# A change to a kernel

A Trainium2 kernel in Tile for eight cores. Each change is traced through the code before it is run; then its result is given, and at the end why.

## The inputs

From the reference program:

~~~python
D_MODEL = 1024
BATCH = 1
SEQ = 256
DEPTH = 2
N_META = 16
CHUNK = 128
PAD = CHUNK
ROPE_THETA = 10000.0
EPS = 1e-6
LB_FLOOR = 1e-30
RET_HEADS = 4
RET_DK = 128
RET_DV = 256
HG_HEADS = 8
HG_DK = 128
HG_DV = 128
DA_HEADS = 8
DA_DH = 64
DA_DV = 2 * DA_DH
N_BRANCH = 3
BRANCH_WIDTH = 1024
D_FF = 2816
CONV_W = 3
Q_BLOCK = 128
MASK_VALUE = -1e30
RET_QK_W = RET_HEADS * RET_DK
RET_V_W = RET_HEADS * RET_DV
HG_K_W = HG_HEADS * HG_DK
HG_V_W = HG_HEADS * HG_DV
DA_QK_W = DA_HEADS * 2 * DA_DH
DA_V_W = DA_HEADS * DA_DV
IN_SPLITS = (RET_QK_W, RET_QK_W, RET_V_W, RET_V_W, HG_K_W, HG_K_W, HG_V_W, HG_V_W, DA_QK_W, DA_QK_W, DA_V_W, N_BRANCH * D_MODEL)
IN_WIDTH = sum(IN_SPLITS)
F32 = jnp.float32
kernel_name = 'hybrid_retention_hgrn2_diffattn_block'
_drawn_inputs = setup_float32
def setup_float32(seed: int = 0) -> dict:
    key = jax.random.key(0)
    ks = jax.random.split(key, 16)
    def nrm(k, shape, scale):
        return jax.random.normal(k, shape, F32) * scale
    return {
        'x': nrm(ks[0], (BATCH, SEQ, D_MODEL), 1.0),
        'meta': nrm(ks[1], (N_META, D_MODEL), 1.0),
        'norm_mix_g': 1.0 + nrm(ks[2], (DEPTH, D_MODEL), 0.02),
        'w_in': nrm(ks[3], (DEPTH, D_MODEL, IN_WIDTH), D_MODEL ** -0.5),
        'w_branch': nrm(ks[4], (DEPTH, N_BRANCH, BRANCH_WIDTH, D_MODEL), BRANCH_WIDTH ** -0.5),
        'w_out': nrm(ks[5], (DEPTH, D_MODEL, D_MODEL), D_MODEL ** -0.5),
        'hg_lb': nrm(ks[6], (DEPTH, HG_K_W), 0.1),
        'da_lambda': nrm(ks[7], (DEPTH, 4, DA_DH), 0.1),
        'da_subln_g': 1.0 + nrm(ks[8], (DEPTH, DA_DV), 0.02),
        'norm_ffn_g': 1.0 + nrm(ks[9], (DEPTH, D_MODEL), 0.02),
        'w_ffn_in': nrm(ks[10], (DEPTH, D_MODEL, 2 * D_FF), D_MODEL ** -0.5),
        'ffn_conv_w': nrm(ks[11], (DEPTH, CONV_W, 2 * D_FF), CONV_W ** -0.5),
        'ffn_conv_b': nrm(ks[12], (DEPTH, 2 * D_FF), 0.01),
        'w_ffn_out': nrm(ks[13], (DEPTH, D_FF, D_MODEL), D_FF ** -0.5),
        'norm_final_g': 1.0 + nrm(ks[14], (D_MODEL,), 0.02),
    }
def setup_float32(seed=0):
    import zlib
    import numpy as np
    out = dict(_drawn_inputs(seed))
    spreads = {}
    factors = {'da_subln_g': 4.753,
     'norm_ffn_g': 2.723,
     'ffn_conv_b': 5.683,
     'norm_final_g': 8.311,
     'hg_lb': 8.0}
    for name, (base, spread) in spreads.items():
        noise = np.random.default_rng([zlib.crc32(name.encode()), seed]).standard_normal(out[name].shape)
        drawn = base * np.exp(spread * noise) if base else spread * noise
        out[name] = __import__('jax').numpy.asarray(drawn.astype(out[name].dtype))
    for name, factor in factors.items():
        out[name] = (out[name] * factor).astype(out[name].dtype)
    return out
def setup_inputs():
    return {k: jnp.asarray(v).astype(jnp.bfloat16) for k, v in setup_float32(0).items()}
~~~

## The kernel

This version passes the check below. Parts that the changes do not touch are left out, as marked.

~~~python
import contextlib
import math
import numpy as np
import concourse.bass as bass
from concourse import mybir
T = 272
NM = 16
TILES = [(0, 128), (128, 128), (256, 16)]
LEV = [1, 2, 4, 8, 16, 32, 64, 128, 256]
AX = ("core_a", "core_b", "hbm")
BF = mybir.dt.bfloat16
F32 = mybir.dt.float32
AF = mybir.ActivationFunctionType
OP = mybir.AluOpType
AXL = mybir.AxisListType
def input_shard_spec():
    return {
        "w_branch": (None, None, None, AX),
        "w_out": (None, None, AX),
        "w_ffn_out": (None, None, AX),
        "hg_lb": (None, AX),
    }
def _constants():
# ... lines 24 to 51 left out
    mats = np.stack([ident, perm(128), perm(64), causal], 1).astype(bf)
# ... lines 53 to 60 left out
    hm = np.tile(m, (4, 1, 1)).astype(bf)
# ... lines 62 to 74 left out
    def __init__(self, rec, kind, shape, dt, name):
        self.rec, self.kind, self.shape, self.dt, self.name = rec, kind, shape, dt, name
        self.real = None
        self.log = []
        self.uses = 0
        self.slot = None
    def __getitem__(self, idx):
        return View(self, (("idx", idx),), _box(self.shape, idx))
class View:
    def __init__(self, buf, chain, box):
        self.buf, self.chain, self.box = buf, chain, box
    def __getitem__(self, idx):
        return View(self.buf, self.chain + (("idx", idx),), self.box)
    def _m(self, name, *a, **k):
        return View(self.buf, self.chain + ((name, a, k),), self.box)
    def rearrange(self, *a, **k):
        return self._m("rearrange", *a, **k)
    def unsqueeze(self, *a, **k):
        return self._m("unsqueeze", *a, **k)
    def broadcast_to(self, *a, **k):
        return self._m("broadcast_to", *a, **k)
    def real(self):
        x = self.buf.real
        for c in self.chain:
            x = x[c[1]] if c[0] == "idx" else getattr(x, c[0])(*c[1], **c[2])
        return x
# ... lines 101 to 113 left out
def _hit(a, b):
    return all(x[0] < y[1] and y[0] < x[1] for x, y in zip(a, b))
def _res(x):
    return x.real() if isinstance(x, View) else x
class Op:
    __slots__ = ("alts", "preds", "succs", "bufs", "prio", "fin", "n", "lat", "bias", "dma", "pre", "pace")
WR = ("out", "accum_out")
class Rec:
    def __init__(self, engines, cap, filler):
        self.eng, self.cap, self.filler = engines, cap, filler
        self.ops, self.group = [], None
        self.slots = {}
    def buf(self, kind, shape, dt, name):
        return Buf(self, kind, list(shape), dt, name)
    def op(self, alts, reads, writes, lat=60, bias=0):
        o = Op()
        o.dma, o.pre, o.pace = 0, 0, False
        o.alts, o.preds, o.succs, o.bufs, o.n, o.lat, o.bias = alts, set(), [], set(), len(self.ops), lat, bias
        for wr, vs in ((False, reads), (True, writes)):
            for v in vs:
                if not isinstance(v, View):
                    continue
                for p, box, pw in v.buf.log:
                    if (pw or wr) and p is not o and _hit(box, v.box):
                        o.preds.add(p)
        for wr, vs in ((False, reads), (True, writes)):
            for v in vs:
                if isinstance(v, View):
                    v.buf.log.append((o, v.box, wr))
                    o.bufs.add(v.buf)
        for b in o.bufs:
            b.uses += 1
        self.ops.append(o)
        return o
    def dma_op(self, eng, run, reads, writes, cost, bias, issue=420, pre=1100):
        o = self.op([(eng, issue, run)], reads, writes, lat=pre + cost + 300, bias=bias)
        o.dma, o.pre, o.pace = cost, pre, eng == "SY" and cost > 500
        return o
    def _split(self, a, kw):
        r, w = [], []
        for i, x in enumerate(a):
            (w if i == 0 else r).append(x)
        for k, x in kw.items():
            (w if k in WR else r).append(x)
        return r, w
# ... lines 159 to 182 left out
    def begin(self):
        self.group = []
    def end(self):
        g, self.group = self.group, None
        r, w, c = [], [], 0
        for spec, meth, a, kw, cost in g:
            r1, w1 = self._split(a, kw)
            r += r1
            w += w1
            c += cost
        def run():
            for spec, meth, a, kw, cost in g:
                i = self._issue(spec, meth, a, kw)
            return i
        self.op([(g[0][0], c, run)], r, w)
    def plan(self, quiet=()):
        ops, cap = self.ops, self.cap
# ... lines 200 to 211 left out
        dma, end = 0.0, 0.0
# ... lines 213 to 293 left out
    def emit(self, plan, alloc, pace):
        pools = {k: [alloc(k, i) for i in range(n)] for k, n in self.cap.items()}
        last = {}
        for o, e, fn, nf, slots, after in plan:
            for b, i in slots:
                t = pools[b.kind][i]
                b.real = t[b.dt] if isinstance(t, dict) else t
            if nf:
                self.filler(nf)
            inst = fn()
            last[o] = inst
            if after is not None and last.get(after) is not None:
                pace(inst, last[after])
def kernel(tc, ins, outs):
    nc = tc.nc
    cos_sin_h, mats_h, hm_h, dec_h = _constants()
    cs_d = nc.inline_tensor(cos_sin_h, name="cs_c")
    mats_d = nc.inline_tensor(mats_h, name="mats_c")
    hm_d = nc.inline_tensor(hm_h, name="hm_c")
    dec_d = nc.inline_tensor(dec_h, name="dec_c")
    groups = [list(range(8))]
    with contextlib.ExitStack() as es:
        cp = es.enter_context(tc.sbuf_pool(name="const", bufs=1))
        pp = es.enter_context(tc.psum_pool(name="ps", bufs=1))
        pid = nc.sync.partition_id()
        nc.scalar.preload_act_table_set("natural_log_exp_and_others")
        NPS, NTF, NTB = 7, 12, 15
        fil = pp.tile([128, 512], F32, name="fil")
        fil_src = cp.tile([128, 512], BF, name="fil_src")
        nc.vector.memset(fil_src[:], 0.0)
        def filler(n):
            for _ in range(n):
                nc.tensor.matmul(fil[:, 0:T], lhsT=fil_src[:, 0:128], rhs=fil_src[:, 0:T], start=True, stop=True)
        R = Rec({"PE": nc.tensor, "V": nc.vector, "S": nc.scalar, "G": nc.gpsimd, "SY": nc.sync},
                {"ps": NPS, "tf": NTF, "tb": NTB}, filler)
        def alloc(kind, i):
            if kind == "ps":
                t = pp.tile([128, 512], F32, name=f"ps{i}")
                return {F32: t, BF: t[:].bitcast(BF)}
            return cp.tile([128, T], F32 if kind == "tf" else BF, name=f"{kind}{i}")
        def D(shape, dt, name):
            b = R.buf(None, shape, dt, name)
            b.real = cp.tile(list(shape), dt, name=name)
            return b
        def tf():
            return R.buf("tf", (128, T), F32, "tf")
        def tb():
            return R.buf("tb", (128, T), BF, "tb")
        def ps(dt=F32):
            return R.buf("ps", (128, 512 if dt == F32 else 1024), dt, "ps")
        def tt(out, a, b, op, n=T, fast=False, eng="V"):
            c = (70 + (0.52 if fast else 1.04) * n, 90 + 2.1 * n)
            R(eng, "tensor_tensor", out=out, in0=a, in1=b, op=op, cost=tuple(c[0] if x == "V" else c[1] for x in eng.split("|")))
        def ts(out, a, s1, op0, s2=None, op1=None, n=T, eng="V"):
            kw = dict(out=out, in0=a, scalar1=s1, scalar2=s2, op0=op0)
            if op1 is not None:
                kw["op1"] = op1
            R(eng, "tensor_scalar", cost=tuple(70 + 0.52 * n if x == "V" else 120 + 2.7 * n for x in eng.split("|")), **kw)
        def stt(out, a, s, b, op0, op1, n=T):
            R("V", "scalar_tensor_tensor", out=out, in0=a, scalar=s, in1=b, op0=op0, op1=op1, cost=80 + 1.04 * n)
        def act(out, a, f, n=T, **kw):
            R("S", "activation", out, a, f, cost=100 + 0.83 * n + 90 * len(kw), **kw)
        def copy(out, a, n=T, eng="V|S"):
            R(eng, "copy", out=out, in_=a, cost=tuple(70 + 1.04 * n if x == "V" else 100 + 0.83 * n for x in eng.split("|")))
        def mm(out, lhsT, rhs, start, stop, n=T, **kw):
            R("PE", "matmul", out, lhsT=lhsT, rhs=rhs, start=start, stop=stop, skip_group_check=True,
              cost=max(26, 0.5 * n), **kw)
        def tr(out, a, idn, n=128):
            R("PE", "transpose", out, a, idn, cost=max(30, 0.5 * n))
        def memset(x, v, eng="V", n=T):
            R(eng, "memset", x, v, cost=60 + 0.5 * n)
        def dma(out, src, cost=1500, eng="SY", bias=0):
            def run():
                return R.eng[eng].dma_start(out=_res(out), in_=_res(src() if callable(src) else src))
            R.dma_op(eng, run, [src], [out], cost, bias)
        x0, x1, x2 = (D((128, 1024), BF, f"x{i}") for i in range(3))
        mats = D((128, 4, 128), BF, "mats")
        sm = D((96, 128), BF, "sm")
# ... lines 372 to 375 left out
        cvr = D((16, 384), BF, "cvr")
        Hx = D((128, 8, T), BF, "Hx")
        hown = D((128, T), BF, "hown")
        gfin = x2
        ident, causal = mats[:, 0, :], mats[:, 3, :]
        Go = [D((128, 8, T), BF, f"go{n}") for n in range(3)]
        Gy = D((128, 8, T), BF, "gy")
        Gh1 = D((128, 8, T), BF, "gh1")
        Ga = [D((128 if i < 2 else 96, 8, T), BF, f"ga{i}") for i in range(3)]
        Gh = D((128, 8, T), BF, "gh")
        Gf = D((128, 8, 2, 128), BF, "gf")
        shared = [g.real[:] for g in (*Go, Gy, Gh1, *Ga, Gh, Gf)]
        xin = ins["x"][0]
        dma(x0[0:16, :], ins["meta"][:, :], 100, "S")
        dma(x0[16:128, :], xin[0:112, :], 700)
        dma(x1[:, :], xin[112:240, :], 800, "S")
        dma(x2[0:16, :], xin[240:256, :], 100)
        dma(mats[:], mats_d[:, :, :], 400, "S")
        memset(sm[:], 0.0)
        dma(sm[0:16, :], ins["norm_mix_g"][:, :].rearrange("l (k p) -> (l k) p", p=128), 50)
        dma(sm[16:32, :], ins["norm_ffn_g"][:, :].rearrange("l (k p) -> (l k) p", p=128), 50, "S")
        dma(sm[32:34, :], ins["hg_lb"][:, :], 50, "S")
        dma(sm[34:36, :], ins["da_subln_g"][:, :], 50, "S")
        wbuf = {}
        for nm in ("hgf", "hgq", "daq", "dak", "req", "rek", "hgg", "reg", "mg0", "mg1", "mg2"):
            wbuf[nm] = D((128, 8, 128), BF, f"w_{nm}")
        wbuf["v"] = D((128, 8, 512), BF, "w_v")
        wbuf["f"] = D((128, 2, 8, 352), BF, "w_f")
        W = [dict(wbuf) for _ in range(2)]
        for l in range(2):
# ... lines 406 to 408 left out
        def load_win(l):
            wi = ins["w_in"][l]
            def piece(dst, off):
                dma(dst, lambda: wi[:, bass.ds(off(), 128)].rearrange("(k p) n -> p k n", p=128), 1456)
            base = {"hgf": 4096, "hgq": 3072, "daq": 7168, "dak": 8192, "hgg": 6144, "reg": 2048,
                    "mg0": 10240, "mg1": 11264, "mg2": 12288}
            for nm in ("hgf", "hgq", "daq", "dak"):
                piece(W[l][nm][:], lambda b=base[nm]: pid * 128 + b)
            wv = W[l]["v"]
            piece(wv[:, :, 0:128], lambda: pid * 128 + 5120)
            piece(wv[:, :, 128:256], lambda: pid * 128 + 9216)
            piece(wv[:, :, 256:384], lambda: pid * 128 + 1024)
            piece(wv[:, :, 384:512], lambda: (pid // 2) * 256 + 1152 - (pid % 2) * 128)
            piece(W[l]["req"][:], lambda: (pid // 2) * 128)
            piece(W[l]["rek"][:], lambda: (pid // 2) * 128 + 512)
            for nm in ("hgg", "reg", "mg0", "mg1", "mg2"):
                piece(W[l][nm][:], lambda b=base[nm]: pid * 128 + b)
        def load_rest(l):
            for n in (1, 2, 0):
                dma(W[l]["b"][:, n], ins["w_branch"][l, n].rearrange("(p k) n -> p k n", k=8), 800)
            dma(W[l]["o"][:], ins["w_out"][l].rearrange("(p k) n -> p k n", k=8), 800)
            src = ins["w_ffn_out"][l].rearrange("(r c) n -> c r n", c=352)
            for i, n in ((0, 128), (1, 128), (2, 96)):
                dma(W[l]["2"][0:n, i], src[128 * i:128 * i + n], 1456 * n // 128)
        def load_wf(l):
            for h in range(2):
                dma(W[l]["f"][:, h], lambda h=h: ins["w_ffn_in"][l, :, bass.ds(pid * 352 + 2816 * h, 352)].rearrange(
                    "(k p) n -> p k n", p=128), 2200)
        load_win(0)
        dma(cs[:], cs_d[:, :, :], 900, "S")
        dma(hm[:], hm_d[:, :, :], 200, "S")
        dma(lamt[:], ins["da_lambda"][:, :, :].partition_broadcast(128), 400, "S")
        dma(dec[:], lambda: dec_d[bass.ds(pid // 2, 1)].rearrange("a p q -> (a p) q"), 400)
        memset(cvr[:], 0.0)
        for l in range(2):
            for h in range(2):
                dma(cvr[(l * 2 + h) * 3:(l * 2 + h) * 3 + 3, 0:352],
                    lambda l=l, h=h: ins["ffn_conv_w"][l, :, bass.ds(pid * 352 + 2816 * h, 352)], 50)
                dma(cvr[12 + l * 2 + h:13 + l * 2 + h, 0:352],
                    lambda l=l, h=h: ins["ffn_conv_b"][l:l + 1, bass.ds(pid * 352 + 2816 * h, 352)], 50)
        load_rest(0)
        load_wf(0)
        ones_bf = D((128, 128), BF, "ones_bf")
        memset(ones_bf[:], 1.0)
        ones_f = D((128, T), F32, "ones_f")
        memset(ones_f[:], 1.0)
        epsb = D((128, 1), F32, "epsb")
        memset(epsb[:], 1e-6)
        vt = [D((128, 512), BF, f"vt{j}") for j in range(3)]
        ret_at = D((128, 432), BF, "ret_at")
        wt = D((128, 432), BF, "wt")
        hD = D((128, 3, 128), BF, "hD")
# ... lines 461 to 474 left out
                    tr(p[:, 128 * k:128 * k + n], xt[0:n, 128 * kk:128 * kk + 128], mats[0:n, 0, 0:n])
                R.end()
                copy(Hx[:, 4 * hf:4 * hf + 4, o:o + n], p[:, 0:512].rearrange("p (k t) -> p k t", k=4)[:, :, 0:n], 4 * n)
        dma(hown[:], lambda: Hx.real[:, bass.ds(pid, 1), :].rearrange("p a t -> p (a t)"), 100)
        R.ops[-1].preds.update(p for p, b, w in Hx.log if w)
        smT = D((128, 96), F32, "smT")
        p = ps(BF)
        tr(p[:, 0:96], sm[:, :], mats[0:96, 0, 0:96])
# ... lines 483 to 505 left out
        R("V", "tensor_reduce", out=ls[:], in_=lp[:].rearrange("p a b c -> p (a b) c"), axis=AXL.X, op=OP.add, cost=340)
# ... lines 507 to 511 left out
        cvT = D((128, 3, 16), F32, "cvT")
# ... lines 513 to 519 left out
        def build_diag(l):
            for h in range(2):
                for i in range(3):
                    for j in range(3):
                        c = (l * 2 + h) * 3 + j
                        ts(dg[l][:, h * 3 + i, j, :], ident, cvT[:, i, c:c + 1], OP.mult, n=128, eng="V|G")
        coll = es.enter_context(tc.collective(replica_groups=groups, shared_outs=shared, sems=18))
        sem_it = iter(coll.sems)
        def bcast(dst, src, pat="R p f -> S p R f", cost=1547, **sizes):
            def run():
                sem = next(sem_it)
                inc = coll.remote_dma_broadcast_einops(_res(dst), _res(src), remote_sem=sem, repeat=pat,
                                                       sizes=sizes or None)
                coll.wait_inc(sem, inc, acquire=[_res(dst)])
            R.dma_op("G", run, [src], [dst], cost, 0, issue=60, pre=300)
        PERM = "R (a b) f -> S (R a) b f"
        def norm_in(H, gcol, want_col):
            Hg, sq = D_Hg, D_sq
            pss = ps()
            for k in range(8):
                ts(Hg[:, k], H[:, k], smT[:, gcol + k:gcol + k + 1], OP.mult)
            for c in range(4):
                R("S", "square", out=sq[:, 2 * c:2 * c + 2], in_=H[:, 2 * c:2 * c + 2], cost=550)
            for c in range(4):
                R.begin()
                for k in (2 * c, 2 * c + 1):
                    mm(pss[:, :T], ones_bf[:], sq[:, k], k == 0, k == 7)
                R.end()
            lnr = tf()
            act(lnr[:], pss[:, :T], AF.Ln, scale=1.0 / 1024, bias=epsb[:])
            r = D_r
            act(r[:], lnr[:], AF.Exp, scale=-0.5)
            rc = None
            if want_col:
                pc = ps()
                R.begin()
                for j, (o, n) in enumerate(TILES):
                    mm(pc[0:n, j:j + 1], r[0:1, o:o + n], ones_f[0:1, 0:1], True, True, 128)
                R.end()
                rc = D_rc
                copy(rc[:, 0:2], pc[:, 0:2], 2)
                copy(rc[0:16, 2:3], pc[0:16, 2:3], 1)
            return Hg, r, rc
        def proj(w, H):
            p = ps()
            for hf in range(2):
                R.begin()
                for k in range(4 * hf, 4 * hf + 4):
                    mm(p[:, :T], w[:, k, :], H[:, k, :], k == 0, k == 7)
                R.end()
            return p
        def nlsig(x):
            e, L = tf(), tf()
            act(e[:], x, AF.Exp, scale=-1.0)
            act(L[:], e[:], AF.Ln, bias=1.0)
            return L
        D_Hg, D_sq = D((128, 8, T), BF, "Hg"), D((128, 8, T), BF, "sq")
        D_r, D_rc = D((128, T), F32, "rstd"), D((128, 3), F32, "rcol")
        kf, hq = D((128, T), BF, "kf"), D((128, T), BF, "hq")
        csr = D((128, 4, T), BF, "csr")
        kd = D((128, T), BF, "kd")
        F = D((128, 9, T), BF, "F")
        pm_, pc_ = D((128, 2, 6, 32), F32, "pm_"), D((128, 2, 32), F32, "pc_")
        pm2 = D((16, 5, 16), F32, "pm2")
        o_hg, o_da, o_re = (D((128, T), BF, f"o{i}") for i in range(3))
        P = [D((128, 2, 256), BF, f"P{j}") for j in range(2)]
        dgm = [D((128, 2, 128), BF, f"dgm{j}") for j in range(2)]
        sml = [[D((128, 2), F32, f"sml{j}{i}") for i in range(3)] for j in range(2)]
        s2, P2, dg2 = D((48, T), F32, "s2"), D((48, T), BF, "P2"), D((48, 16), BF, "dg2")
        nm2, sl2, ri2 = (D((48, 1), F32, f"s2{i}") for i in range(3))
        qr, kr = D((128, T), BF, "qr"), D((128, T), BF, "kr")
        sgb = [D((128, T), BF, f"mg{n}_s") for n in range(3)]
        yb, h1b, h1, h2b, h2 = D((128, T), BF, "yb"), D((128, T), BF, "h1b"), D((128, T), F32, "h1"), D((128, T), BF, "h2b"), D((128, T), F32, "h2")
        ab = [D((128, T), BF, f"a{i}") for i in range(3)]
        wcol = [0, 272, 416]
        for l in range(2):
            w = W[l]
            H = Hx if l == 0 else Gh
            Hg, r, rc = norm_in(H, 8 * l, True)
            p = proj(w["hgf"], Hg)
            fl = tf()
            tt(fl[:], p[:, :T], r[:], OP.mult)
            ts(fl[:], fl[:], -43.0, OP.max)
            L = nlsig(fl[:])
# ... lines 604 to 607 left out
            R("V", "tensor_tensor_scan", out=cb[:], data0=ones_f[:], data1=lf[:], initial=0.0, op0=OP.mult, op1=OP.add, cost=620)
# ... lines 609 to 612 left out
            def roped(wname, pm, ti, outs_):
                p = proj(w[wname], Hg)
                qb = tb()
                copy(qb[:], p[:, :T])
                p2 = ps()
                mm(p2[:, :T], mats[:, pm, :], qb[:], True, True)
                t1, t2 = tb(), tb()
                tt(t1[:], qb[:], csr[:, ti], OP.mult, fast=True, eng="V|G")
                tt(t2[:], p2[:, :T], csr[:, ti + 1], OP.mult)
                for dst, lo, hi, a, b in outs_:
                    tt(dst, t1[lo:hi, a:b], t2[lo:hi, a:b], OP.add, n=b - a, fast=True)
# ... lines 624 to 626 left out
            for j, (o, n) in enumerate(TILES):
                p = ps()
                for hf in range(4):
                    R.begin()
                    for k in range(2 * hf, 2 * hf + 2):
                        mm(p[0:n, :], Hg[:, k, o:o + n], w["v"][:, k, :], k == 0, k == 7, 512)
                    R.end()
                act(vt[j][0:n, :], p[0:n, :], AF.Copy, 512, scale=rc[0:n, j:j + 1])
            for li, m in enumerate(LEV):
                Dm, E = tf(), tb()
                if m <= 64:
                    nb = T // (2 * m)
                    full = nb * 2 * m
                    def sp(x):
                        return x.rearrange("p (b h m) -> p b h m", h=2, m=m)
# ... lines 642 to 659 left out
                def pick(a, b):
                    return (kf[:, a:b], hq[:, a:b]) if v == 0 else (F[:, v - 1, a:b], F[:, v - 1, a:b])
# ... lines 662 to 674 left out
            R("V", "tensor_reduce", out=pc_[:], in_=pm_[:].rearrange("p j v q -> p j q v"), axis=AXL.X, op=OP.add, cost=470)
# ... lines 676 to 678 left out
            R("V", "tensor_reduce", out=hD[0:16, 2, 0:16], in_=pm2[:].rearrange("p v q -> p q v"), axis=AXL.X, op=OP.add, cost=150)
# ... lines 680 to 706 left out
            def sumsq(srcs):
                pss = ps()
                for i, s_ in enumerate(srcs):
                    q_ = tb()
                    act(q_[:], s_, AF.Square)
                    mm(pss[:, :T], ones_bf[:], q_[:], i == 0, i == len(srcs) - 1)
                ln = tf()
                act(ln[:], pss[:, :T], AF.Ln, scale=1.0 / (128 * len(srcs)), bias=epsb[:])
                return ln
            def gate(wname):
                p = proj(w[wname], Hg)
                g_, gc = tb(), tb()
                tt(g_[:], p[:, :T], r[:], OP.mult)
                ts(gc[:], g_[:], -43.0, OP.max)
                return g_, nlsig(gc[:])
            def gated(src, ln, gl, dst):
                g_, L = gl
                s_ = tb()
                L2 = tf()
                stt(L2[:], ln[:], 0.5, L[:], OP.mult, OP.add)
                act(s_[:], L2[:], AF.Exp, scale=-1.0)
                s3 = tb()
                tt(s3[:], s_[:], g_[:], OP.mult, fast=True)
                tt(dst, src, s3[:], OP.mult)
            ghg = gate("hgg")
            lnh = sumsq([oh[:, :T]])
            gated(oh[:, :T], lnh, ghg, o_hg[:])
            bcast(Go[1][:], o_hg[:], PERM, b=8)
            pw = ps()
            for j, (o, n) in enumerate(TILES):
                kn = o + n
# ... lines 738 to 746 left out
                    R("V", "tensor_reduce", out=nmx[:], in_=sv, axis=AXL.X, op=OP.max, negate=True, cost=80 + 2.08 * kn)
# ... lines 748 to 764 left out
                    R("V", "tensor_reduce", out=nm2[:], in_=s2[:], axis=AXL.X, op=OP.max, negate=True, cost=350)
# ... lines 766 to 778 left out
            def av(vcol, A):
                po_ = ps()
                R.begin()
                for j, (o, n) in enumerate(TILES):
                    mm(po_[:, o:T], vt[j][:, vcol:vcol + 128], A[:, wcol[j]:wcol[j] + T - o], j == 0, j == 2, T - o)
                R.end()
                return po_
            od = av(128, wt)
            lnd = sumsq([od[:, :T]])
            sd = tf()
            act(sd[:], lnd[:], AF.Exp, scale=-0.5)
            stt(o_da[:], od[:, :T], sub[:, l:l + 1], sd[:], OP.mult, OP.mult)
            bcast(Go[2][:], o_da[:], PERM, b=8)
            roped("req", 1, 0, [(qr[:], 0, 128, 0, T)])
            roped("rek", 1, 0, [(kr[:], 0, 128, 0, T)])
            psr = ps()
            R.begin()
            for j, (o, n) in enumerate(TILES):
                mm(psr[0:n, wcol[j]:wcol[j] + T - o], kr[:, o:o + n], qr[:, o:T], True, True, T - o)
            R.end()
            tt(ret_at[:, 0:416], psr[:, 0:416], dec[:, 0:416], OP.mult, 416)
            tt(ret_at[0:16, 416:432], psr[0:16, 416:432], dec[0:16, 416:432], OP.mult, 16)
            or0 = av(256, ret_at)
            or1 = av(384, ret_at)
            lnr_ = sumsq([or0[:, :T], or1[:, :T]])
            grg = gate("reg")
            gated(or0[:, :T], lnr_, grg, o_re[:])
            bcast(Go[0][:], o_re[:], PERM, b=8)
            for n in range(3):
                _, L = gate(f"mg{n}")
                act(sgb[n][:], L[:], AF.Exp, scale=-1.0)
# ... lines 810 to 826 left out
            bcast(Gy[:], yb[:], PERM, b=8)
            p = proj(w["o"], Gy)
            hprev = hown if l == 0 else h2
            tt(h1b[:], p[:, :T], hprev[:], OP.add)
            bcast(Gh1[:], h1b[:])
            tt(h1[:], p[:, :T], hprev[:], OP.add)
            if l == 0:
                build_diag(0)
                build_diag(1)
            Hf, rf, _ = norm_in(Gh1, 16 + 8 * l, False)
            for i, n in ((0, 128), (1, 128), (2, 96)):
                cps = []
                for h in range(2):
# ... lines 840 to 851 left out
                    R.end()
                    cps.append(pc)
                gx, gc, e, e2, s_, s3 = (tf() for _ in range(6))
                ts(gx[0:n], cps[0][0:n, :T], cvT[0:n, i, 12 + 2 * l:13 + 2 * l], OP.add, n=2 * T)
                ts(gc[0:n], gx[0:n], -43.0, OP.max)
                act(e[0:n], gc[0:n], AF.Exp, scale=-1.0)
                act(e2[0:n], e[0:n], AF.Ln, bias=1.0)
                act(s_[0:n], e2[0:n], AF.Exp, scale=-1.0)
                tt(s3[0:n], s_[0:n], gx[0:n], OP.mult)
                stt(ab[i][0:n], cps[1][0:n, :T], cvT[0:n, i, 13 + 2 * l:14 + 2 * l], s3[0:n], OP.add, OP.mult)
                bcast(Ga[i][:], ab[i][0:n, :], cost=1547 * n // 128)
            if l == 0:
                load_wf(1)
# ... lines 865 to 867 left out
                for k in range(8):
                    mm(p[:, :T], w["2"][0:n, i, k, :], Ga[i][:, k, :], i == 0 and k == 0, i == 2 and k == 7)
                R.end()
            tt(h2b[:], p[:, :T], h1[:], OP.add)
            if l == 0:
                bcast(Gh[:], h2b[:])
                tt(h2[:], p[:, :T], h1[:], OP.add)
                dma(gfin[:], ins["norm_final_g"][:].partition_broadcast(128), 800)
            else:
                pt = ps(BF)
                R.begin()
                for j in range(2):
                    tr(pt[:, 128 * j:128 * j + 128], h2b[:, 16 + 128 * j:144 + 128 * j], ident)
                R.end()
                hft = D((128, 2, 128), BF, "hft")
                copy(hft[:].rearrange("p a b -> p (a b)"), pt[:, 0:256], 256)
                bcast(Gf[:], hft[:], "R p a b -> S p R a b")
                for j in range(2):
                    ss = D((128, 3), F32, f"ss{j}")
                    act(D_sq[:, :, 0:128], Gf[:, :, j, :], AF.Square, 1024, accum_out=ss[:, 0:1])
                    act(ss[:, 1:2], ss[:, 0:1], AF.Ln, 1, scale=1.0 / 1024, bias=epsb[:])
                    act(ss[:, 2:3], ss[:, 1:2], AF.Exp, 1, scale=-0.5)
                    ot = (x0, x1)[j]
                    stt(ot[:].rearrange("p (r d) -> p r d", r=8), Gf[:, :, j, :], ss[:, 2:3],
                        gfin[:].rearrange("p (r d) -> p r d", r=8), OP.mult, OP.mult, 1024)
                    dma(outs[0][0, 128 * j:128 * j + 128, :], ot[:], 800)
        def pace(inst, after):
            tc.add_manual_dep(inst.ins, after.ins.name,
                              mybir.DependencyInfo(mybir.DependencyClass.Sync, mybir.DependencyReason.DATA), reason="pace")
        plan, end, sends = R.plan()
        for _ in range(2):
            p2 = R.plan(sends)
            sends = p2[2]
            if p2[1] < end:
                plan, end = p2[0], p2[1]
        with nc.allow_low_precision("scores feed a bf16 matmul"), tc.manual_schedule():
            R.emit(plan, alloc, pace)
~~~

## The check

Each version is built for the chip and then run in the instruction-level simulator with its race detector on. The run must end, and the outputs must be finite and agree with the reference within bounds. A version can fail by a data race, a semaphore race, a deadlock, NaN or inf, wrong values, a read of memory that it has not written, or a refusal by the build. The simulator fills memory that was never written with NaN and refuses most reads of bytes that still belong to an earlier tile. Tile gives a tile its slot at its first write; tiles of one tag take their slots in the order in which the code first writes them, while other ready work may be reordered; a deadlock over slots is found when the kernel is built.

## Change 1, to the kernel above

~~~diff
--- before.py
+++ after.py
@@ -4,6 +4,7 @@
 import concourse.bass as bass
 from concourse import mybir
 T = 272
+BIAS = {"hg": 0, "da": 1500, "re": 3000, "rqk": 0}
 NM = 16
 TILES = [(0, 128), (128, 128), (256, 16)]
 LEV = [1, 2, 4, 8, 16, 32, 64, 128, 256]
@@ -145,9 +146,9 @@
             b.uses += 1
         self.ops.append(o)
         return o
-    def dma_op(self, eng, run, reads, writes, cost, bias, issue=420, pre=1100):
+    def dma_op(self, eng, run, reads, writes, cost, bias, issue=420, pre=1100, paced=False):
         o = self.op([(eng, issue, run)], reads, writes, lat=pre + cost + 300, bias=bias)
-        o.dma, o.pre, o.pace = cost, pre, eng == "SY" and cost > 500
+        o.dma, o.pre, o.pace = cost, pre, paced
         return o
     def _split(self, a, kw):
         r, w = [], []
@@ -311,15 +312,19 @@
     mats_d = nc.inline_tensor(mats_h, name="mats_c")
     hm_d = nc.inline_tensor(hm_h, name="hm_c")
     dec_d = nc.inline_tensor(dec_h, name="dec_c")
+    sel_h = np.zeros((4, 8, 128))
+    for h in range(4):
+        sel_h[h, 2 * h:2 * h + 2] = 1.0
+    sel_d = nc.inline_tensor(sel_h.astype(dec_h.dtype), name="sel_c")
     groups = [list(range(8))]
     with contextlib.ExitStack() as es:
         cp = es.enter_context(tc.sbuf_pool(name="const", bufs=1))
         pp = es.enter_context(tc.psum_pool(name="ps", bufs=1))
         pid = nc.sync.partition_id()
         nc.scalar.preload_act_table_set("natural_log_exp_and_others")
-        NPS, NTF, NTB = 7, 12, 15
+        NPS, NTF, NTB = 7, 12, 13
         fil = pp.tile([128, 512], F32, name="fil")
-        fil_src = cp.tile([128, 512], BF, name="fil_src")
+        fil_src = cp.tile([128, T], BF, name="fil_src")
         nc.vector.memset(fil_src[:], 0.0)
         def filler(n):
             for _ in range(n):
@@ -362,10 +367,10 @@
             R("PE", "transpose", out, a, idn, cost=max(30, 0.5 * n))
         def memset(x, v, eng="V", n=T):
             R(eng, "memset", x, v, cost=60 + 0.5 * n)
-        def dma(out, src, cost=1500, eng="SY", bias=0):
+        def dma(out, src, cost=1500, eng="SY", bias=0, paced=False, after=None):
             def run():
                 return R.eng[eng].dma_start(out=_res(out), in_=_res(src() if callable(src) else src))
-            R.dma_op(eng, run, [src], [out], cost, bias)
+            R.dma_op(eng, run, [src, after], [out], cost, bias, paced=paced)
         x0, x1, x2 = (D((128, 1024), BF, f"x{i}") for i in range(3))
         mats = D((128, 4, 128), BF, "mats")
         sm = D((96, 128), BF, "sm")
@@ -383,23 +388,27 @@
         Gh1 = D((128, 8, T), BF, "gh1")
         Ga = [D((128 if i < 2 else 96, 8, T), BF, f"ga{i}") for i in range(3)]
         Gh = D((128, 8, T), BF, "gh")
-        Gf = D((128, 8, 2, 128), BF, "gf")
-        shared = [g.real[:] for g in (*Go, Gy, Gh1, *Ga, Gh, Gf)]
+        Gf = D((128, 8, 2, 130), BF, "gf")
+        Gr = D((128, 8, T), BF, "gr")
+        Gs, Gq1, Gq2 = (D((8, T), BF, f"gs{i}") for i in range(3))
+        shared = [g.real[:] for g in (*Go, Gy, Gh1, *Ga, Gh, Gf, Gr, Gs, Gq1, Gq2)]
         xin = ins["x"][0]
-        dma(x0[0:16, :], ins["meta"][:, :], 100, "S")
-        dma(x0[16:128, :], xin[0:112, :], 700)
-        dma(x1[:, :], xin[112:240, :], 800, "S")
-        dma(x2[0:16, :], xin[240:256, :], 100)
-        dma(mats[:], mats_d[:, :, :], 400, "S")
+        dma(x0[0:16, :], ins["meta"][:, :], 100, "S", 40000)
+        dma(x0[16:128, :], xin[0:112, :], 700, "SY", 40000)
+        dma(x1[:, :], xin[112:240, :], 800, "S", 35000)
+        dma(x2[0:16, :], xin[240:256, :], 100, "SY", 35000)
+        dma(mats[:], mats_d[:, :, :], 400, "S", 40000)
         memset(sm[:], 0.0)
         dma(sm[0:16, :], ins["norm_mix_g"][:, :].rearrange("l (k p) -> (l k) p", p=128), 50)
         dma(sm[16:32, :], ins["norm_ffn_g"][:, :].rearrange("l (k p) -> (l k) p", p=128), 50, "S")
         dma(sm[32:34, :], ins["hg_lb"][:, :], 50, "S")
         dma(sm[34:36, :], ins["da_subln_g"][:, :], 50, "S")
+        dma(sm[36:38, :], lambda: ins["norm_ffn_g"][:, bass.ds(pid * 128, 128)], 50)
+        dma(sm[38:40, :], lambda: ins["norm_mix_g"][:, bass.ds(pid * 128, 128)], 50)
         wbuf = {}
-        for nm in ("hgf", "hgq", "daq", "dak", "req", "rek", "hgg", "reg", "mg0", "mg1", "mg2"):
+        for nm in ("hgf", "hgq", "daq", "dak", "rqk", "hgg", "reg", "mg0", "mg1", "mg2"):
             wbuf[nm] = D((128, 8, 128), BF, f"w_{nm}")
-        wbuf["v"] = D((128, 8, 512), BF, "w_v")
+        wbuf["v"] = D((128, 8, 384), BF, "w_v")
         wbuf["f"] = D((128, 2, 8, 352), BF, "w_f")
         W = [dict(wbuf) for _ in range(2)]
         for l in range(2):
@@ -409,7 +418,7 @@
         def load_win(l):
             wi = ins["w_in"][l]
             def piece(dst, off):
-                dma(dst, lambda: wi[:, bass.ds(off(), 128)].rearrange("(k p) n -> p k n", p=128), 1456)
+                dma(dst, lambda: wi[:, bass.ds(off(), 128)].rearrange("(k p) n -> p k n", p=128), 1456, paced=l == 1)
             base = {"hgf": 4096, "hgq": 3072, "daq": 7168, "dak": 8192, "hgg": 6144, "reg": 2048,
                     "mg0": 10240, "mg1": 11264, "mg2": 12288}
             for nm in ("hgf", "hgq", "daq", "dak"):
@@ -418,34 +427,32 @@
             piece(wv[:, :, 0:128], lambda: pid * 128 + 5120)
             piece(wv[:, :, 128:256], lambda: pid * 128 + 9216)
             piece(wv[:, :, 256:384], lambda: pid * 128 + 1024)
-            piece(wv[:, :, 384:512], lambda: (pid // 2) * 256 + 1152 - (pid % 2) * 128)
-            piece(W[l]["req"][:], lambda: (pid // 2) * 128)
-            piece(W[l]["rek"][:], lambda: (pid // 2) * 128 + 512)
+            piece(W[l]["rqk"][:], lambda: (pid % 2) * 512 + (pid // 2) * 128)
             for nm in ("hgg", "reg", "mg0", "mg1", "mg2"):
                 piece(W[l][nm][:], lambda b=base[nm]: pid * 128 + b)
         def load_rest(l):
             for n in (1, 2, 0):
-                dma(W[l]["b"][:, n], ins["w_branch"][l, n].rearrange("(p k) n -> p k n", k=8), 800)
-            dma(W[l]["o"][:], ins["w_out"][l].rearrange("(p k) n -> p k n", k=8), 800)
+                dma(W[l]["b"][:, n], ins["w_branch"][l, n].rearrange("(p k) n -> p k n", k=8), 800, paced=l == 1)
+            dma(W[l]["o"][:], ins["w_out"][l].rearrange("(p k) n -> p k n", k=8), 800, paced=l == 1)
             src = ins["w_ffn_out"][l].rearrange("(r c) n -> c r n", c=352)
             for i, n in ((0, 128), (1, 128), (2, 96)):
-                dma(W[l]["2"][0:n, i], src[128 * i:128 * i + n], 1456 * n // 128)
+                dma(W[l]["2"][0:n, i], src[128 * i:128 * i + n], 1456 * n // 128, paced=l == 1)
         def load_wf(l):
             for h in range(2):
                 dma(W[l]["f"][:, h], lambda h=h: ins["w_ffn_in"][l, :, bass.ds(pid * 352 + 2816 * h, 352)].rearrange(
-                    "(k p) n -> p k n", p=128), 2200)
+                    "(k p) n -> p k n", p=128), 2200, paced=l == 1)
         load_win(0)
         dma(cs[:], cs_d[:, :, :], 900, "S")
         dma(hm[:], hm_d[:, :, :], 200, "S")
         dma(lamt[:], ins["da_lambda"][:, :, :].partition_broadcast(128), 400, "S")
         dma(dec[:], lambda: dec_d[bass.ds(pid // 2, 1)].rearrange("a p q -> (a p) q"), 400)
+        sel = D((8, 128), BF, "sel")
+        dma(sel[:], lambda: sel_d[bass.ds(pid // 2, 1)].rearrange("a p q -> (a p) q"), 10)
         memset(cvr[:], 0.0)
-        for l in range(2):
-            for h in range(2):
-                dma(cvr[(l * 2 + h) * 3:(l * 2 + h) * 3 + 3, 0:352],
-                    lambda l=l, h=h: ins["ffn_conv_w"][l, :, bass.ds(pid * 352 + 2816 * h, 352)], 50)
-                dma(cvr[12 + l * 2 + h:13 + l * 2 + h, 0:352],
-                    lambda l=l, h=h: ins["ffn_conv_b"][l:l + 1, bass.ds(pid * 352 + 2816 * h, 352)], 50)
+        for h in range(2):
+            dma(cvr[h * 6:h * 6 + 6, 0:352],
+                lambda h=h: ins["ffn_conv_w"][:, :, bass.ds(pid * 352 + 2816 * h, 352)].rearrange("l j n -> (l j) n"), 50)
+            dma(cvr[12 + h * 2:14 + h * 2, 0:352], lambda h=h: ins["ffn_conv_b"][:, bass.ds(pid * 352 + 2816 * h, 352)], 50)
         load_rest(0)
         load_wf(0)
         ones_bf = D((128, 128), BF, "ones_bf")
@@ -454,7 +461,7 @@
         memset(ones_f[:], 1.0)
         epsb = D((128, 1), F32, "epsb")
         memset(epsb[:], 1e-6)
-        vt = [D((128, 512), BF, f"vt{j}") for j in range(3)]
+        vt = [D((128, 384), BF, f"vt{j}") for j in range(3)]
         ret_at = D((128, 432), BF, "ret_at")
         wt = D((128, 432), BF, "wt")
         hD = D((128, 3, 128), BF, "hD")
@@ -475,8 +482,7 @@
                     tr(p[:, 128 * k:128 * k + n], xt[0:n, 128 * kk:128 * kk + 128], mats[0:n, 0, 0:n])
                 R.end()
                 copy(Hx[:, 4 * hf:4 * hf + 4, o:o + n], p[:, 0:512].rearrange("p (k t) -> p k t", k=4)[:, :, 0:n], 4 * n)
-        dma(hown[:], lambda: Hx.real[:, bass.ds(pid, 1), :].rearrange("p a t -> p (a t)"), 100)
-        R.ops[-1].preds.update(p for p, b, w in Hx.log if w)
+        dma(hown[:], lambda: Hx.real[:, bass.ds(pid, 1), :].rearrange("p a t -> p (a t)"), 100, after=Hx[:])
         smT = D((128, 96), F32, "smT")
         p = ps(BF)
         tr(p[:, 0:96], sm[:, :], mats[0:96, 0, 0:96])
@@ -521,19 +527,19 @@
             for h in range(2):
                 for i in range(3):
                     for j in range(3):
-                        c = (l * 2 + h) * 3 + j
+                        c = h * 6 + l * 3 + j
                         ts(dg[l][:, h * 3 + i, j, :], ident, cvT[:, i, c:c + 1], OP.mult, n=128, eng="V|G")
-        coll = es.enter_context(tc.collective(replica_groups=groups, shared_outs=shared, sems=18))
+        coll = es.enter_context(tc.collective(replica_groups=groups, shared_outs=shared, sems=26))
         sem_it = iter(coll.sems)
-        def bcast(dst, src, pat="R p f -> S p R f", cost=1547, **sizes):
+        def bcast(dst, src, pat="R p f -> S p R f", cost=1547, bias=0, **sizes):
             def run():
                 sem = next(sem_it)
                 inc = coll.remote_dma_broadcast_einops(_res(dst), _res(src), remote_sem=sem, repeat=pat,
                                                        sizes=sizes or None)
                 coll.wait_inc(sem, inc, acquire=[_res(dst)])
-            R.dma_op("G", run, [src], [dst], cost, 0, issue=60, pre=300)
+            R.dma_op("G", run, [src], [dst], cost, bias, issue=60, pre=300)
         PERM = "R (a b) f -> S (R a) b f"
-        def norm_in(H, gcol, want_col):
+        def norm_in(H, gcol):
             Hg, sq = D_Hg, D_sq
             pss = ps()
             for k in range(8):
@@ -549,17 +555,29 @@
             act(lnr[:], pss[:, :T], AF.Ln, scale=1.0 / 1024, bias=epsb[:])
             r = D_r
             act(r[:], lnr[:], AF.Exp, scale=-0.5)
-            rc = None
-            if want_col:
-                pc = ps()
-                R.begin()
-                for j, (o, n) in enumerate(TILES):
-                    mm(pc[0:n, j:j + 1], r[0:1, o:o + n], ones_f[0:1, 0:1], True, True, 128)
-                R.end()
-                rc = D_rc
-                copy(rc[:, 0:2], pc[:, 0:2], 2)
-                copy(rc[0:16, 2:3], pc[0:16, 2:3], 1)
-            return Hg, r, rc
+            return Hg, r
+        def send_row(src, dst):
+            q_, pss = tb(), ps()
+            act(q_[:], src, AF.Square)
+            mm(pss[0:1, :T], ones_bf[:, 0:1], q_[:], True, True)
+            row = rows[row_it[0] % 2]
+            row_it[0] += 1
+            copy(row[:], pss[0:1, :T])
+            bcast(dst[:], row[:], "R p f -> S (R p) f", 60)
+        def gather_ln(G_, lhs, width):
+            pr, ln = ps(), tf()
+            mm(pr[:, :T], lhs, G_[:], True, True)
+            act(ln[:], pr[:, :T], AF.Ln, scale=1.0 / width, bias=epsb[:])
+            return ln
+        def rcol(r):
+            pc = ps()
+            R.begin()
+            for j, (o, n) in enumerate(TILES):
+                mm(pc[0:n, j:j + 1], r[0:1, o:o + n], ones_f[0:1, 0:1], True, True, 128)
+            R.end()
+            copy(D_rc[:, 0:2], pc[:, 0:2], 2)
+            copy(D_rc[0:16, 2:3], pc[0:16, 2:3], 1)
+            return D_rc
         def proj(w, H):
             p = ps()
             for hf in range(2):
@@ -573,12 +591,13 @@
             act(e[:], x, AF.Exp, scale=-1.0)
             act(L[:], e[:], AF.Ln, bias=1.0)
             return L
-        D_Hg, D_sq = D((128, 8, T), BF, "Hg"), D((128, 8, T), BF, "sq")
-        D_r, D_rc = D((128, T), F32, "rstd"), D((128, 3), F32, "rcol")
+        D_Hg = D((128, 8, T), BF, "Hg")
+        D_r, D_r2, D_rc = D((128, T), F32, "rstd"), D((128, T), F32, "rstd2"), D((128, 3), F32, "rcol")
         kf, hq = D((128, T), BF, "kf"), D((128, T), BF, "hq")
         csr = D((128, 4, T), BF, "csr")
         kd = D((128, T), BF, "kd")
         F = D((128, 9, T), BF, "F")
+        D_sq = F
         pm_, pc_ = D((128, 2, 6, 32), F32, "pm_"), D((128, 2, 32), F32, "pc_")
         pm2 = D((16, 5, 16), F32, "pm2")
         o_hg, o_da, o_re = (D((128, T), BF, f"o{i}") for i in range(3))
@@ -587,15 +606,22 @@
         sml = [[D((128, 2), F32, f"sml{j}{i}") for i in range(3)] for j in range(2)]
         s2, P2, dg2 = D((48, T), F32, "s2"), D((48, T), BF, "P2"), D((48, 16), BF, "dg2")
         nm2, sl2, ri2 = (D((48, 1), F32, f"s2{i}") for i in range(3))
-        qr, kr = D((128, T), BF, "qr"), D((128, T), BF, "kr")
+        qkx, qkr = D((128, T), BF, "qkx"), D((128, 2, T), BF, "qkr")
+        rows = [D((1, T), BF, f"row{i}") for i in range(2)]
+        row_it = [0]
         sgb = [D((128, T), BF, f"mg{n}_s") for n in range(3)]
         yb, h1b, h1, h2b, h2 = D((128, T), BF, "yb"), D((128, T), BF, "h1b"), D((128, T), F32, "h1"), D((128, T), BF, "h2b"), D((128, T), F32, "h2")
         ab = [D((128, T), BF, f"a{i}") for i in range(3)]
+        hg_ = D((128, T), F32, "hg_")
         wcol = [0, 272, 416]
         for l in range(2):
             w = W[l]
-            H = Hx if l == 0 else Gh
-            Hg, r, rc = norm_in(H, 8 * l, True)
+            if l == 0:
+                Hg, r = norm_in(Hx, 0)
+            else:
+                Hg, r = Gh, D_r
+                act(r[:], gather_ln(Gq2, ones_bf[0:8, :], 1024)[:], AF.Exp, scale=-0.5)
+            rc = rcol(r)
             p = proj(w["hgf"], Hg)
             fl = tf()
             tt(fl[:], p[:, :T], r[:], OP.mult)
@@ -629,9 +655,9 @@
                 for hf in range(4):
                     R.begin()
                     for k in range(2 * hf, 2 * hf + 2):
-                        mm(p[0:n, :], Hg[:, k, o:o + n], w["v"][:, k, :], k == 0, k == 7, 512)
+                        mm(p[0:n, 0:384], Hg[:, k, o:o + n], w["v"][:, k, :], k == 0, k == 7, 384)
                     R.end()
-                act(vt[j][0:n, :], p[0:n, :], AF.Copy, 512, scale=rc[0:n, j:j + 1])
+                act(vt[j][0:n, :], p[0:n, 0:384], AF.Copy, 384, scale=rc[0:n, j:j + 1])
             for li, m in enumerate(LEV):
                 Dm, E = tf(), tb()
                 if m <= 64:
@@ -731,7 +757,7 @@
             ghg = gate("hgg")
             lnh = sumsq([oh[:, :T]])
             gated(oh[:, :T], lnh, ghg, o_hg[:])
-            bcast(Go[1][:], o_hg[:], PERM, b=8)
+            bcast(Go[1][:], o_hg[:], PERM, bias=BIAS["hg"], b=8)
             pw = ps()
             for j, (o, n) in enumerate(TILES):
                 kn = o + n
@@ -788,22 +814,23 @@
             sd = tf()
             act(sd[:], lnd[:], AF.Exp, scale=-0.5)
             stt(o_da[:], od[:, :T], sub[:, l:l + 1], sd[:], OP.mult, OP.mult)
-            bcast(Go[2][:], o_da[:], PERM, b=8)
-            roped("req", 1, 0, [(qr[:], 0, 128, 0, T)])
-            roped("rek", 1, 0, [(kr[:], 0, 128, 0, T)])
+            bcast(Go[2][:], o_da[:], PERM, bias=BIAS["da"], b=8)
+            roped("rqk", 1, 0, [(qkx[:], 0, 128, 0, T)])
+            bcast(Gr[:], qkx[:], bias=BIAS["rqk"])
+            dma(qkr[:], lambda: Gr.real[:, bass.ds((pid // 2) * 2, 2), :], 200, after=Gr[:])
             psr = ps()
             R.begin()
             for j, (o, n) in enumerate(TILES):
-                mm(psr[0:n, wcol[j]:wcol[j] + T - o], kr[:, o:o + n], qr[:, o:T], True, True, T - o)
+                mm(psr[0:n, wcol[j]:wcol[j] + T - o], qkr[:, 1, o:o + n], qkr[:, 0, o:T], True, True, T - o)
             R.end()
             tt(ret_at[:, 0:416], psr[:, 0:416], dec[:, 0:416], OP.mult, 416)
             tt(ret_at[0:16, 416:432], psr[0:16, 416:432], dec[0:16, 416:432], OP.mult, 16)
             or0 = av(256, ret_at)
-            or1 = av(384, ret_at)
-            lnr_ = sumsq([or0[:, :T], or1[:, :T]])
+            send_row(or0[:, :T], Gs)
+            lnr_ = gather_ln(Gs, sel[:], 256)
             grg = gate("reg")
             gated(or0[:, :T], lnr_, grg, o_re[:])
-            bcast(Go[0][:], o_re[:], PERM, b=8)
+            bcast(Go[0][:], o_re[:], PERM, bias=BIAS["re"], b=8)
             for n in range(3):
                 _, L = gate(f"mg{n}")
                 act(sgb[n][:], L[:], AF.Exp, scale=-1.0)
@@ -827,13 +854,16 @@
             bcast(Gy[:], yb[:], PERM, b=8)
             p = proj(w["o"], Gy)
             hprev = hown if l == 0 else h2
-            tt(h1b[:], p[:, :T], hprev[:], OP.add)
+            ts(hg_[:], hprev[:], smT[:, 36 + l:37 + l], OP.mult)
+            stt(h1b[:], p[:, :T], smT[:, 36 + l:37 + l], hg_[:], OP.mult, OP.add)
             bcast(Gh1[:], h1b[:])
             tt(h1[:], p[:, :T], hprev[:], OP.add)
+            send_row(h1[:], Gq1)
             if l == 0:
                 build_diag(0)
                 build_diag(1)
-            Hf, rf, _ = norm_in(Gh1, 16 + 8 * l, False)
+            Hf, rf = Gh1, D_r2
+            act(rf[:], gather_ln(Gq1, ones_bf[0:8, :], 1024)[:], AF.Exp, scale=-0.5)
             for i, n in ((0, 128), (1, 128), (2, 96)):
                 cps = []
                 for h in range(2):
@@ -852,13 +882,13 @@
                     R.end()
                     cps.append(pc)
                 gx, gc, e, e2, s_, s3 = (tf() for _ in range(6))
-                ts(gx[0:n], cps[0][0:n, :T], cvT[0:n, i, 12 + 2 * l:13 + 2 * l], OP.add, n=2 * T)
+                ts(gx[0:n], cps[0][0:n, :T], cvT[0:n, i, 12 + l:13 + l], OP.add, n=2 * T)
                 ts(gc[0:n], gx[0:n], -43.0, OP.max)
                 act(e[0:n], gc[0:n], AF.Exp, scale=-1.0)
                 act(e2[0:n], e[0:n], AF.Ln, bias=1.0)
                 act(s_[0:n], e2[0:n], AF.Exp, scale=-1.0)
                 tt(s3[0:n], s_[0:n], gx[0:n], OP.mult)
-                stt(ab[i][0:n], cps[1][0:n, :T], cvT[0:n, i, 13 + 2 * l:14 + 2 * l], s3[0:n], OP.add, OP.mult)
+                stt(ab[i][0:n], cps[1][0:n, :T], cvT[0:n, i, 14 + l:15 + l], s3[0:n], OP.add, OP.mult)
                 bcast(Ga[i][:], ab[i][0:n, :], cost=1547 * n // 128)
             if l == 0:
                 load_wf(1)
@@ -868,29 +898,39 @@
                 for k in range(8):
                     mm(p[:, :T], w["2"][0:n, i, k, :], Ga[i][:, k, :], i == 0 and k == 0, i == 2 and k == 7)
                 R.end()
-            tt(h2b[:], p[:, :T], h1[:], OP.add)
             if l == 0:
+                ts(hg_[:], h1[:], smT[:, 39:40], OP.mult)
+                stt(h2b[:], p[:, :T], smT[:, 39:40], hg_[:], OP.mult, OP.add)
                 bcast(Gh[:], h2b[:])
                 tt(h2[:], p[:, :T], h1[:], OP.add)
-                dma(gfin[:], ins["norm_final_g"][:].partition_broadcast(128), 800)
+                send_row(h2[:], Gq2)
+                dma(gfin[:, 0:128], lambda: ins["norm_final_g"][bass.ds(pid * 128, 128)].partition_broadcast(128), 100)
             else:
+                tt(h2b[:], p[:, :T], h1[:], OP.add)
                 pt = ps(BF)
                 R.begin()
                 for j in range(2):
                     tr(pt[:, 128 * j:128 * j + 128], h2b[:, 16 + 128 * j:144 + 128 * j], ident)
                 R.end()
-                hft = D((128, 2, 128), BF, "hft")
-                copy(hft[:].rearrange("p a b -> p (a b)"), pt[:, 0:256], 256)
+                hft, ss = D((128, 2, 130), BF, "hft"), D((128, 2, 3), F32, "ss")
+                ptv = pt[:, 0:256].rearrange("p (j d) -> p j d", j=2)
+                tt(hft[:, :, 0:128], ptv, gfin[:, 0:128].unsqueeze(1).broadcast_to([128, 2, 128]), OP.mult, 256)
+                for j in range(2):
+                    act(D_sq[:, j, 0:128], pt[:, 128 * j:128 * j + 128], AF.Square, 128, accum_out=ss[:, j, 0:1])
+                copy(hft[:, :, 128:129], ss[:, :, 0:1], 2, "V")
                 bcast(Gf[:], hft[:], "R p a b -> S p R a b")
+                R("V", "tensor_reduce", out=ss[:, :, 0:1], in_=Gf[:, :, :, 128:129].rearrange("p r j c -> p j c r"), axis=AXL.X,
+                  op=OP.add, cost=90)
+                act(ss[:, :, 1:2], ss[:, :, 0:1], AF.Ln, 2, scale=1.0 / 1024, bias=epsb[:])
+                act(ss[:, :, 2:3], ss[:, :, 1:2], AF.Exp, 2, scale=-0.5)
                 for j in range(2):
-                    ss = D((128, 3), F32, f"ss{j}")
-                    act(D_sq[:, :, 0:128], Gf[:, :, j, :], AF.Square, 1024, accum_out=ss[:, 0:1])
-                    act(ss[:, 1:2], ss[:, 0:1], AF.Ln, 1, scale=1.0 / 1024, bias=epsb[:])
-                    act(ss[:, 2:3], ss[:, 1:2], AF.Exp, 1, scale=-0.5)
                     ot = (x0, x1)[j]
-                    stt(ot[:].rearrange("p (r d) -> p r d", r=8), Gf[:, :, j, :], ss[:, 2:3],
-                        gfin[:].rearrange("p (r d) -> p r d", r=8), OP.mult, OP.mult, 1024)
-                    dma(outs[0][0, 128 * j:128 * j + 128, :], ot[:], 800)
+                    ov = ot[:].rearrange("p (r d) -> p r d", r=8)
+                    if j == 0:
+                        ts(ov, Gf[:, :, j, 0:128], ss[:, j, 2:3], OP.mult, n=1024)
+                    else:
+                        act(ov, Gf[:, :, j, 0:128], AF.Copy, 1024, scale=ss[:, j, 2:3])
+                    dma(outs[0][0, 128 * j:128 * j + 128, :], ot[:], 800, ("SY", "S")[j])
         def pace(inst, after):
             tc.add_manual_dep(inst.ins, after.ins.name,
                               mybir.DependencyInfo(mybir.DependencyClass.Sync, mybir.DependencyReason.DATA), reason="pace")
@@ -900,5 +940,6 @@
             sends = p2[2]
             if p2[1] < end:
                 plan, end = p2[0], p2[1]
+        print("MODEL", end)
         with nc.allow_low_precision("scores feed a bf16 matmul"), tc.manual_schedule():
             R.emit(plan, alloc, pace)
~~~

### Trace

1. Hunks in the diff's order.
 - `BIAS` is new. `dma_op` gains `paced`, and `dma` gains `paced` and `after`.
 - `sel_h` (4,8,128) is added; NTB goes 15→13; `fil_src` becomes [128,T].
 - `Gf` becomes (128,8,2,130). `Gr`, `Gs`, `Gq1` and `Gq2` are new shared tiles.
 - The x loads get biases; `sm` rows 36–39 are filled.
 - `req`/`rek` become `rqk`; `v` and `vt` shrink to 384 columns; `cvr` is regrouped.
 - The `hown` edge goes through `after=`. Semaphores go 18→26.
 - `norm_in` is split; `send_row`, `gather_ln` and `rcol` are new; `D_sq = F`.
 - Layer 1 takes `Gh` as `Hg`. Retention exchanges q and k through `Gr`.
 - `h1b`/`h2b` are pre-scaled by the norm gains. The final norm is rebuilt round `hft` (128,2,130).

2. Does each broadcast have a semaphore? Each layer sends Go[1], Go[2], Gr, Gs, Go[0], Gy, Gh1, Gq1 and three Ga: 11, so 22 for both. Layer 0 adds Gh and Gq2, layer 1 adds Gf: 25 in all. `sems=26` covers them, and `next(sem_it)` gives each its own. No semaphore is shared between sends.

3. Convolution rows: the source is flattened `(l j)` into `cvr[h*6:h*6+6]`, so row h*6+l*3+j matches `c = h * 6 + l * 3 + j`. For h=1,l=1,j=2 both give 11. Biases land at 12+2h+l; the readers use `12 + l` and `14 + l`. These agree.

4. Does the q/k exchange pick the right head? Core 5 loads offset 1*512+2*128=768, the k block of head 2; core 4 loads 256, its q block. `Gr[p,R,f]` is sliced at `(pid // 2) * 2`=4, count 2, so `qkr[:,0]` is q and `qkr[:,1]` is k, as the score matmul uses them. Core 7 slices 6 and 7, the end of the axis. The lambda is no View, but `after=Gr[:]` puts the read into the log, so the DMA follows the broadcast in the plan.

5. Can a layer-1 write to `Gr` or `Gs` overtake a layer-0 reader on another core? A layer-1 `qkx` needs `Gh` from all eight cores. Each core's `h2b` follows, through Gy, Go[0] and `o_re`, its own reads of `Gs` and `qkr`. `Gq1` readers feed `ab`, hence Ga and `h2b`. The chain closes this. The rows alternate 0,1,0 in layer 0 and 1,0 in layer 1; rewriting `rows[0]` is logged against the earlier send that reads it.

6. Retention norm: `or0` now holds 128 of 256 columns. `send_row` writes `pss[0:1]` with M=1, and `"R p f -> S (R p) f"` with p=1 lands core R on partition R of `Gs`. `sel` rows 2h and 2h+1 are ones, so K=8 sums the two halves, and width 256 equals the old 128*2. `sel_h.astype(dec_h.dtype)` relies on `dec_h` being bf16; `_constants` is left out, so nothing is concluded from it.

7. Pre-scaled norms: `sm` 36–37 are this core's `norm_ffn_g` rows, 38–39 its `norm_mix_g` rows. `h1b = p*g + hprev*g` uses 36+l; `h2b` uses column 39, layer 1's mix gain. Sums of squares come from unscaled `h1`/`h2`, divided by 1024. `D_r` serves the mixer and `D_r2` the FFN. The copy into `smT` is left out; its tile and the transpose both cover 96 columns. The arithmetic agrees with scaling after the gather.

8. `D_sq = F`: both names are one Buf, so the log orders the squares before F's layer-0 writers, and F's last readers before the final squares. `F` has nine rows, and `sq` uses 0–7. Space: the removed `sq` tile (4352 bytes a partition) equals the new `Gr`, and the smaller weights, `vt` and two `tb` slots outweigh the rest. The total falls slightly.

9. PSUM: `pt` is read by Vector (`tt`) and by Scalar (`Square`). The Trainium skill says any two engines on one bank and quadrant collide, reads included. Both reads are ordinary tracked accesses to one tile, and Tile serializes same-bank pairs of two engines within a tensor. Vector has only one PSUM input there, since `gfin` is in SBUF. This closes.

10. The tail, by columns. `hft` is `D((128, 2, 130), BF, "hft")`, a fresh const tile built only in layer 1. Who writes it?
 - `tt(hft[:, :, 0:128], ...)` writes columns 0–127 for j=0,1.
 - `copy(hft[:, :, 128:129], ss[:, :, 0:1], 2, "V")` writes column 128.
 - Column 129 has no writer: no memset and no other slice of `hft` is printed, and the tile is a new name, so no left-out older line can fill it.

11. Who reads column 129? `bcast(Gf[:], hft[:], "R p a b -> S p R a b")` takes the whole tile, 2*130 elements a partition. So 2 elements on each of 128 partitions, 512 bytes in all, are read unwritten on every core, on every schedule. The previous version filled its (128,2,128) `hft` completely before the send.

12. Does the value matter downstream? The reduce takes `Gf[:, :, :, 128:129]`, and the scaling takes `0:128`. Column 129 arrives as fill in `Gf` and no later instruction reads it, so the output stays finite and right. The failure, if taken, is the read itself rather than a wrong result. The printed criterion names a read of memory that the kernel has not written. Whether the simulator applies it to a DMA's source is the one open point.

13. Remaining tail: `ss[:, j, 0:1]` for both j is written by the accumulators before the copy; the reduce then rewrites it after the send, ordered by the log. `gfin[:, 0:128]` is loaded in layer 0, and only those columns are read. The output DMAs follow their writers.

14. Weighing: indices, semaphores, cross-core reuse and arithmetic close. The one fault on every schedule is the broadcast of `hft[:]` with column 129 unwritten. The forecast is a refusal of that read, held with moderate confidence because the bytes are never used after the transfer.

Verdict before the run: it reads memory that it has not written, or goes out of bounds (chance of passing: 42 in 100).

### Result

The version read memory that it had not written, or went out of bounds.

~~~text
concourse.bass_interp.WorkerFailure: Worker process crashed during simulation: 1 (exit code 1), 2 (exit code 1), 3 (exit code 1), 4 (exit code 1), 5 (exit code 1), 6 (exit code 1), 7 (exit code 1), 8 (exit code 1)
Worker 1 raised RuntimeError: Attempt to read data for sbuf tensor hft_232 (id: 130) accessed memory that's partially uninitialized
(The other workers' errors are in this exception's `raised`, and on stderr.)
~~~

## Trying a fix

Steps 10 and 11 found this fault. The message's `hft_232` is the tile `hft`, and "partially uninitialized" is column 129 for both values of j, read by the last broadcast. The repair tried here writes that column before the send; every other printed broadcast source is written in full.

~~~diff
--- before.py
+++ after.py
@@ -914,4 +914,5 @@
                 R.end()
                 hft, ss = D((128, 2, 130), BF, "hft"), D((128, 2, 3), F32, "ss")
+                memset(hft[:, :, 129:130], 0.0, n=2)
                 ptv = pt[:, 0:256].rearrange("p (j d) -> p j d", j=2)
                 tt(hft[:, :, 0:128], ptv, gfin[:, 0:128].unsqueeze(1).broadcast_to([128, 2, 128]), OP.mult, 256)
~~~

The memset fills the two missing elements on all 128 partitions, and the log puts it before the send, whose source is `hft[:]`. Its box meets neither the product's nor the copy's, so it adds no other edge. It needs no tile, slot or semaphore: 25 sends still stand against 26. The remaining risk is a race or a wrong value in the tail after the broadcast, which the first run never reached; that risk looks small. Chance of passing: 83 in 100.

The patched version passed the check.

The run confirms that writing column 129 ends the refusal and that no second fault was hidden behind it; the patched version was not run on a chip. The patch cures the read, though outputs stay the same. It keeps the whole change, adding one small Vector memset and one needed edge. "every other printed broadcast source is written in full" holds for those whose writers are printed; the writer of `yb` is left out, so for that tile it was a guess before the run, and the pass bears it out. The try's statement that the memset adds no other edge rests on `_box`, whose code is left out.

## Why change 1 failed

The rule comes from the check and the message: a read of bytes never written by a broadcast with `repeat=` is refused, even where the value is not used later. A broadcast with `repeat=` is a push, so each core reads its own tile, and it reads the padding too.

By the code, a chip would not be harmed: the stale bytes land in padding of `Gf` that the printed readers skip. Before the change, one copy of `pt[:, 0:256]` filled the tile whole.

The trace in hindsight. The forecast was right, and steps 10 and 11 decided it. The count of 2 elements on 128 partitions, 512 bytes, holds. The first result settles the doubt left open in step 12: the simulator does refuse unwritten bytes in this broadcast's source. The patched version's pass agrees with step 14, which found one fault on every schedule.

Step 6 left the dtype of `sel` open because `_constants` is left out. Step 7 leaned on the left-out copy into `smT`. Step 9 rests on Tile, which serializes two engines' accesses to one bank of the same tensor. The 25 semaphores recount as 22 plus `Gh`, `Gq2` and `Gf`. Step 8's 4352 bytes is 8*272*2. Step 10 gives one false reason: `hft` is not a new name, since the previous version made a tile of that name at the same place. Its conclusion holds all the same, because the tile is made in that branch and no line after it is left out.

To carry over. When a tile that is read whole, by a broadcast or by any other instruction, is widened, check that its writers together cover the whole range that is read, padding included, even when nothing uses the padding afterwards.
